# A change to a kernel

A Trainium2 kernel in raw Bass. Each change is traced through the code before it is run; then its result is given, and at the end why.

## The inputs

From the reference program:

~~~python
D_MODEL = 1024
BATCH = 1
SEQ = 1024
DEPTH = 1
CHUNK = 64
HEAD_DIM = 64
EPS = 1e-6
NEG_INF = -1e30
GDN_HEADS = D_MODEL // (2 * HEAD_DIM)
GDN_WIDTH = GDN_HEADS * HEAD_DIM
GDN_CONV = 4
SWA_Q_HEADS = D_MODEL // (2 * HEAD_DIM)
SWA_KV_HEADS = SWA_Q_HEADS // 4
SWA_WIDTH = SWA_Q_HEADS * HEAD_DIM
SWA_KV_WIDTH = SWA_KV_HEADS * HEAD_DIM
SWA_WINDOW = 128
SWA_WIN_CHUNKS = -(-SWA_WINDOW // CHUNK)
REL_BUCKETS = 32
REL_MAX_DIST = 128
MIX_WIDTH = GDN_WIDTH + SWA_WIDTH
IN_SIZES = (GDN_WIDTH, GDN_WIDTH, GDN_WIDTH, GDN_WIDTH, GDN_HEADS, GDN_HEADS, SWA_WIDTH, SWA_KV_WIDTH, SWA_KV_WIDTH)
IN_WIDTH = 4 * GDN_WIDTH + 2 * GDN_HEADS + SWA_WIDTH + 2 * SWA_KV_WIDTH
PEER_HEADS = 8
PEER_NKEYS = 128
PEER_EXPERTS = PEER_NKEYS * PEER_NKEYS
PEER_TOPK = 16
PEER_KEY_HALF = 128
PEER_BLOCK = 128
PLE_DIM = 256
kernel_name = 'hybrid_gdn_swa_peer_block'
_drawn_inputs = setup_inputs
def setup_inputs(seed: int = 0) -> dict:
    key = jax.random.key(seed)
    ks = jax.random.split(key, 21)
    f32 = jnp.float32
    L = DEPTH
    def nrm(k, shape, scale):
        return jax.random.normal(k, shape, f32) * scale
    def gain(k, shape):
        return 1.0 + 0.05 * jax.random.normal(k, shape, f32)
    return {
        'x': nrm(ks[0], (BATCH, SEQ, D_MODEL), 1.0),
        'p': nrm(ks[1], (DEPTH, BATCH, SEQ, PLE_DIM), 1.0),
        'g_mix': gain(ks[2], (L, D_MODEL)),
        'w_in': nrm(ks[3], (L, D_MODEL, IN_WIDTH), D_MODEL ** -0.5),
        'gdn_conv_w': nrm(ks[4], (L, GDN_CONV, 3 * GDN_WIDTH), GDN_CONV ** -0.5),
        'gdn_a_log': jnp.log(jax.random.uniform(ks[5], (L, GDN_HEADS), f32, 1.0, 16.0)),
        'gdn_dt_bias': jnp.log(jnp.expm1(jax.random.uniform(ks[6], (L, GDN_HEADS), f32, 1e-3, 0.1))),
        'gdn_norm_g': gain(ks[7], (L, HEAD_DIM)),
        'swa_q_norm_g': gain(ks[8], (L, HEAD_DIM)),
        'swa_k_norm_g': gain(ks[9], (L, HEAD_DIM)),
        'swa_sinks': nrm(ks[10], (L, SWA_Q_HEADS), 0.5),
        'rel_bias': nrm(ks[11], (REL_BUCKETS, SWA_Q_HEADS), 0.1),
        'w_out': nrm(ks[12], (L, MIX_WIDTH, D_MODEL), MIX_WIDTH ** -0.5),
        'g_ffn': gain(ks[13], (L, D_MODEL)),
        'peer_w_query': nrm(ks[14], (L, D_MODEL, PEER_HEADS * 2 * PEER_KEY_HALF), D_MODEL ** -0.5),
        'peer_sub_keys': nrm(ks[15], (L, 2, PEER_HEADS, PEER_NKEYS, PEER_KEY_HALF), PEER_KEY_HALF ** -0.5),
        'peer_u': nrm(ks[16], (L, PEER_EXPERTS, D_MODEL), D_MODEL ** -0.5),
        'peer_v': nrm(ks[17], (L, PEER_EXPERTS, D_MODEL), 0.3),
        'g_ple': gain(ks[18], (L, D_MODEL)),
        'ple_w_gate': nrm(ks[19], (L, D_MODEL, D_MODEL), D_MODEL ** -0.5),
        'ple_w_proj': nrm(ks[20], (L, PLE_DIM, D_MODEL), PLE_DIM ** -0.5),
    }
def setup_inputs(seed=0):
    import zlib
    import numpy as np
    out = dict(_drawn_inputs(seed))
    spreads = {}
    factors = {'swa_q_norm_g': 5.724,
     'swa_k_norm_g': 5.395,
     'swa_sinks': 8.0,
     'rel_bias': 3.615,
     'g_ple': 6.711}
    for name, (base, spread) in spreads.items():
        noise = np.random.default_rng([zlib.crc32(name.encode()), seed]).standard_normal(out[name].shape)
        drawn = base * np.exp(spread * noise) if base else spread * noise
        out[name] = __import__('jax').numpy.asarray(drawn.astype(out[name].dtype))
    for name, factor in factors.items():
        out[name] = (out[name] * factor).astype(out[name].dtype)
    return out
~~~

## The kernel

This version passes the check below. Parts that the changes do not touch are left out, as marked.

~~~python
from contextlib import ExitStack
import numpy as np
import concourse.bass as bass
from concourse import mybir
ALU = mybir.AluOpType
ACT = mybir.ActivationFunctionType
AX = mybir.AxisListType
F32 = mybir.dt.float32
U32 = mybir.dt.uint32
P = 128
D = 1024
DC = D // P
SEQ = 1024
NT = SEQ // P
# ... lines 15 to 20 left out
TOKW = 2832 - QKV
# ... lines 22 to 28 left out
RELS = 320
PLE = 256
PH = 8
NKEYS = 128
TOPK = 16
NHH = 2 * PH
SLOTS = PH * TOPK
G = 8
NG = SLOTS // G
QCOL = 256
NQ = PH * 2 * 128 // QCOL
# ... lines 40 to 51 stand in the diff
    n = np.abs(rel)
    large = exact + (np.log(np.maximum(n, 1) / exact) / np.log(REL_MAX_DIST / exact) * (half - exact)).astype(np.int32)
    return (rel > 0).astype(np.int32) * half + np.where(n < exact, n, np.minimum(large, half - 1)).astype(np.int32)
def constants():
    c = np.zeros((P, C_ALL), np.float32)
    i = np.arange(P)
    row, col = i[:, None], i[None, :]
# ... lines 59 to 65 left out
    for l in range(LEVELS):
        at = C_LEVEL + l * P
        c[:, at:at + P] = (row >> (l + 1) == col >> (l + 1)) & ((col >> l) & 1 == 1) & ((row >> l) & 1 == 0)
    w = np.arange(WIN)[None, :]
    seen = np.where(row < CHUNK, w < 2 * CHUNK, w >= CHUNK)
# ... lines 71 to 76 stand in the diff
                 swa_sinks, rel_bias, w_out, g_ffn, peer_w_query, peer_sub_keys, peer_u, peer_v, g_ple, ple_w_gate,
# ... lines 78 to 80 left out
    sub_keys, table_u, table_v = peer_sub_keys[0], peer_u[0], peer_v[0]
# ... lines 82 to 86 left out
    with ExitStack() as ctx:
        def signal(name):
            return ctx.enter_context(nc.semaphore(name))
# ... lines 90 to 123 left out
        c_pT_ready = signal("c_pT_ready")
# ... lines 125 to 138 stand in the diff
        v_landed = [signal(f"v_landed{u}") for u in range(G)]
        weights_ready = signal("weights_ready")
        diag_ready = signal("diag_ready")
# ... lines 142 to 145 left out
        vector_front = signal("vector_front")
# ... lines 147 to 197 left out
        scores_ready = signal("scores_ready")
# ... lines 199 to 219 left out
        xb_ready = signal("xb_ready")
        vector_step = signal("vector_step")
        wait_carrier = signal("wait_carrier")
        def sb(where, name, shape, dt=F32):
            return where.enter_context(nc.sbuf_tensor(name, shape, dt))
        bank = [ctx.enter_context(nc.psum_tensor(f"bank{i}", [P, 512], F32)) for i in range(6)]
        acc = ctx.enter_context(nc.psum_tensor("expert_sum", [P, D], F32))
        cst = sb(ctx, "constants", [P, C_ALL])
        ident = cst[:, C_ID:C_ID + P]
# ... lines 229 to 240 left out
        with ExitStack() as a_ctx:
# ... lines 242 to 249 left out
            a_cv = [sb(a_ctx, f"conv_sum{u}", [P, SEQ]) for u in range(2)]
# ... lines 251 to 275 stand in the diff
            vcur = sb(b_ctx, "values_here", [P, P])
        def part(kb, cols):
            return arena[:, int(kb * KB):int(kb * KB) + cols]
# ... lines 279 to 287 left out
        amT = part(37.25, 8 * P).rearrange("p (s n) -> p s n", n=P)
# ... lines 289 to 295 stand in the diff
        nwT, u_sb, v_new, o_inter = knT, part(27.25, GW), part(29.25, GW), part(0, GW)
# ... lines 297 to 302 left out
        h1 = part(11.25, D)
        n2T = part(15.25, D).rearrange("p (c n) -> p c n", n=P)
        h_junk = part(0, D)
        qr = [part(19.25 + u, QCOL) for u in range(2)]
# ... lines 307 to 313 stand in the diff
        ctop = part(7, SLOTS).rearrange("p (h k) -> p h k", k=TOPK)
        cidx = part(7.5, SLOTS).rearrange("p (h k) -> p h k", k=TOPK).bitcast(U32)
        chalf = part(8, SLOTS).rearrange("p (h k) -> p h k", k=TOPK).bitcast(U32)
        chalf_f = part(8.5, 2 * SLOTS).rearrange("p (f s) -> p f s", f=2)
        e_half = part(9.5, 2 * SLOTS).rearrange("p (f s) -> p f s", f=2)
# ... lines 319 to 360 left out
        def _(sp):
# ... lines 362 to 364 left out
            with nc.allow_non_contiguous_dma("vectors of parameters, a few KB, loaded once"):
                sp.dma_start(g_mix_c[:], g_mix[0].rearrange("(c p) -> p c", p=P)).then_inc(g_mix_loaded, 16)
                w_in_v = w_in.rearrange("(c p) n -> p c n", p=P)
                for n in range(3):
                    cols = slice(n * 512, min(n * 512 + 512, TOKW))
# ... lines 370 to 413 left out
            sp.dma_start(bias_t[:], bass.AP(tensor=rel_dram.tensor, offset=WIN - 1 - CHUNK,
                                            ap=[[RELS - 1, P], [P * RELS, NH], [1, WIN]])).then_inc(bias_loaded, 16)
# ... lines 416 to 419 left out
            def experts_store(t):
                sp.wait_ge(h2_ready, (t + 1) * 2)
                sp.dma_start(h2_dram[bass.ds(t * P, P), :], h2_sb[:]).then_inc(h2_stored, 16)
            def front_loads(t):
                at = bass.ds(t * P, P)
                sp.wait_ge(vector_front, t)
                sp.sem_inc(wait_carrier)
                sp.dma_start(qkv_in, conv_dram.rearrange("(c p) n -> p c n", p=P)[:, :, at]).then_inc(qkv_loaded, 16)
                sp.dma_start(tokp, tok_dram[at, :]).then_inc(tok_loaded, 16)
                for i in range(NQ):
# ... lines 430 to 434 left out
                    if i >= 2:
                        sp.wait_ge(query_mm, t * NQ + i - 1)
# ... lines 437 to 444 left out
            sp.wait_ge(vector_front, NT)
            sp.wait_ge(h2_stored, 16 * (NT - 2))
            sp.dma_start(g_ple_b, g_ple.broadcast_to([P, D])).then_inc(c_gain_loaded, 16)
# ... lines 448 to 458 left out
            for u in range(2):
# ... lines 460 to 504 stand in the diff
                return nc.scalar.activation(out_, in_, func, **kw)
# ... lines 506 to 510 left out
            def token_out(t, u, more=True):
                act.wait_ge(a_nT_ready, (t + u + 1) * 2)
                nc.scalar.copy(a_nT[:, :, bass.ds((t + u) * P, P)], a_nTt[u][:]).then_inc(a_nT_copied, 1)
                for n, width in enumerate((512, 512, TOKW - 1024)):
# ... lines 515 to 517 left out
                    nc.scalar.copy(a_tok[u][:, n * 512:n * 512 + width], bank[2 + n][:, 0:width]).then_inc(a_tok_ready, 1)
# ... lines 519 to 530 left out
            def channel_pair(ct):
                for u in range(2):
                    for half in range(2):
                        act.wait_ge(a_channels_mm, (ct + u) * 2 + half + 1)
                        nc.scalar.copy(a_in[u][:, CONV - 1 + half * 512:CONV - 1 + half * 512 + 512],
                                            bank[2 * u + half][:, :]).then_inc(a_in_ready, 1)
# ... lines 537 to 540 left out
            for b in range(4):
                act.wait_ge(keys_T, b + 1)
                half, h0 = b // 2, (b % 2) * 4
                nc.scalar.copy(keysT[:].rearrange("p (h f) n -> p f h n", f=2)[:, half, h0:h0 + 4, :],
                               bank[4 + b % 2][:, :].rearrange("p (h n) -> p h n", n=P)).then_inc(keysT_ready, 1)
            for h in range(NH):
                act.wait_ge(rel_mm, h + 1)
                nc.scalar.copy(rel_rows[:, h, :], bank[4 + h % 2][:, 0:RELS]).then_inc(rel_rows_ready, 1)
# ... lines 549 to 606 left out
            def piece8(t):
# ... lines 608 to 620 left out
                nc.scalar.copy(mixT[:, 0:4, :].rearrange("p s n -> p (s n)"), bank[0][:, :]).then_inc(mix_ready, 1)
# ... lines 622 to 632 left out
            def piece11(t):
                act.wait_ge(av_mm, t + 1)
                nc.scalar.copy(mixT[:, 4:8, :].rearrange("p s n -> p (s n)"), bank[5][:, :]).then_inc(mix_ready, 1)
# ... lines 636 to 639 left out
            def normed_T(t):
                for i in range(2):
                    act.wait_ge(n2_T, 2 * t + i + 1)
                    nc.scalar.copy(n2T[:, 4 * i:4 * i + 4, :].rearrange("p s n -> p (s n)"), bank[2 + i][:, :]).then_inc(n2T_ready, 1)
            def query_pair(t, pair):
                for u in range(2):
                    act.wait_ge(query_mm, NQ * t + 2 * pair + u + 1)
                    nc.scalar.copy(qr[u], bank[4 - u][:, 0:QCOL]).then_inc(qr_ready, 1)
                for u in range(2):
                    act.wait_ge(qr_T, NQ * t + 2 * pair + u + 1)
                    nc.scalar.copy(qrT[u].rearrange("p s n -> p (s n)"),
                                   bank[(5, 2)[u]][:, 0:QCOL]).then_inc(qrT_ready, 1)
                for u in range(2):
                    act.wait_ge(score_mm, NQ * t + 2 * pair + u + 1)
                    at = 2 * (2 * pair + u)
                    nc.scalar.copy(scores[:, at:at + 2, :].rearrange("p s n -> p (s n)"),
                                   bank[u][:, 0:QCOL]).then_inc(scores_ready, 1)
            def piece_gate(t, cols=slice(0, SLOTS)):
                act.wait_ge(gate_arg, 1 if cols.stop == EARLY * G else t + 2)
                f(gate_new[:, cols], gate_new[:, cols], ACT.Exp).then_inc(gate_exp, 1)
            pieces = [lambda t: (piece0(t), piece1(t)), decays_of, lambda t: (piece2(t), piece3(t)),
                      lambda t: (level(t, 1), level(t, 2)), lambda t: (level(t, 3), level(t, 4)), piece6,
                      lambda t: (attention_norm(t), piece8(t)), lambda t: (piece9(t), piece10(t)),
# ... lines 663 to 690 stand in the diff
                else:
# ... lines 692 to 701 left out
            def gate_half(k, n):
                act.wait_ge(h1_mm, 2 * NT + 2 * k + n + 1)
                act.wait_ge(c_gated, k)
# ... lines 705 to 711 stand in the diff
                elif g == NG - 1:
                    pass
# ... lines 714 to 716 left out
                else:
# ... lines 718 to 724 stand in the diff
                gate_half(NT - 1, n)
        @block.tensor
        def _(pe):
            def mm(out_, lhsT, rhs, start=True, stop=True, **kw):
                return nc.tensor.matmul(out_, lhsT, rhs, start=start, stop=stop, **kw)
# ... lines 730 to 739 left out
            def project_tile(t, u):
                first = isinstance(t, int) and t + u == 0
# ... lines 742 to 784 left out
            for h in range(NH):
                if h >= 2:
                    pe.wait_ge(rel_rows_ready, h - 1)
                mm(bank[4 + h % 2][:, 0:RELS], rel_sb[:, h:h + 1].broadcast_to([REL_BUCKETS, P]),
                   cst[0:REL_BUCKETS, C_REL:C_REL + RELS]).then_inc(rel_mm, 1)
# ... lines 790 to 793 left out
            pe.wait_ge(a_in_ready, QKV // P * 2)
# ... lines 795 to 800 stand in the diff
                        last.then_inc(qkv_tok, 1)
# ... lines 802 to 944 left out
            def piece12(t):
                fill(2)
                pe.wait_ge(xb_ready, t + 1)
# ... lines 948 to 953 left out
            def query_pair(t, pair):
                n = NQ * t + 2 * pair
                for u in range(2):
                    fill(1)
                    pe.wait_ge(wq_loaded[u], 8 * (QKV // P) + 16 * (NQ // 2) * t + 16 * pair + 16)
                    for c in range(DC):
                        last = mm(bank[4 - u][:, 0:QCOL], n2T[:, c, :], wq[u][:, c, :], c == 0, c == DC - 1)
                    last.then_inc(query_mm, 1)
                for u in range(2):
                    fill(1)
                    pe.wait_ge(qr_ready, n + u + 1)
                    for s in range(2):
                        last = turn(bank[(5, 2)[u]][:, s * P:s * P + P], qr[u][:, s * P:s * P + P])
                    last.then_inc(qr_T, 1)
                for u in range(2):
                    fill(1)
                    pe.wait_ge(qrT_ready, n + u + 1)
                    pe.wait_ge(scores_ready, n - 1 + u if pair else NQ * t)
                    for s in range(2):
                        last = mm(bank[u][:, s * P:s * P + P], qrT[u][:, s, :], keysT[:, 2 * (2 * pair + u) + s, :])
                    last.then_inc(score_mm, 1)
            pieces = [piece0, piece1, lambda t: (piece2(t), piece3(t)), lambda t: (level(t, 1), level(t, 2)),
                      lambda t: (level(t, 3), level(t, 4)), lambda t: (piece6(t), piece7(t, 0), piece7(t, 1)), piece8,
                      lambda t: (piece9(t), piece10(t)), lambda t: (piece11(t), project_out(1)),
                      lambda t: (piece12(t), query_pair(t, 0)), lambda t: query_pair(t, 1), lambda t: query_pair(t, 2),
                      lambda t: query_pair(t, 3), lambda t: None, lambda t: None]
            def add_h1(t):
                pe.wait_ge(h2_ready, t * 2)
# ... lines 982 to 1011 stand in the diff
# ... lines 1012 to 1014 left out
            def turn_rows(k):
                pe.wait_ge(xb_ready, NT + k + 1)
# ... lines 1017 to 1021 left out
            def gate(k, n):
# ... lines 1023 to 1028 left out
            def project_p(k, n):
                pe.wait_ge(c_pT_ready, k + 1)
                for c in range(PLE // P):
                    last = mm(bank[(5, 2)[n]][:, :], c_pT[:, c, :], wp_sb[:, c, n * 512:n * 512 + 512],
                              c == 0, c == PLE // P - 1)
# ... lines 1034 to 1041 stand in the diff
                if g == NG - 1:
                    turn_p(NT - 1)
                elif g % 2:
                    turn_p(k)
                    turn_rows(k)
                    gate(k, 0)
                elif g:
# ... lines 1049 to 1056 stand in the diff
            for n in range(2):
                gate(NT - 1, n)
        @block.vector
        def _(dve):
            v = nc.vector
            counted = [0]
            def steps(t):
                counted[0] += 1
                return counted[0]
# ... lines 1066 to 1071 left out
            with dve.Fori(0, NT // 2) as pair:
                t = pair * 2
                for u in range(2):
                    dve.wait_ge(row_squares, t + u + 1)
                    mean_to_ms(a_rs[:, u:u + 1], a_ss[:, u:u + 1], D).then_inc(mean_square, 1)
# ... lines 1077 to 1079 left out
                    v.tensor_scalar(a_n[u][:], a_x[u][:], a_rs[:, u:u + 1], None, ALU.mult).then_inc(a_n_ready, 1)
                    for i in range(2):
                        dve.wait_ge(a_turned, (t + u) * 2 + i + 1)
                        v.tensor_tensor(a_nTt[u][:, 4 * i:4 * i + 4, :], bank[i][:, :].rearrange("p (c n) -> p c n", n=P),
                                             per_head(g_mix_c[:, 4 * i:4 * i + 4], 4, P), ALU.mult).then_inc(a_nT_ready, 1)
            dve.wait_ge(taps_loaded, 16 * CONV)
            with dve.Fori(0, QKV // P // 2) as pair:
                ct = pair * 2
                for u in range(2):
                    dve.wait_ge(a_in_ready, (ct + u + 1) * 2)
                    for k in range(CONV):
                        tap = conv_c[:, k, bass.ds(ct + u, 1)]
                        if k == 0:
                            ins = v.tensor_scalar(a_cv[u][:], a_in[u][:, k:k + SEQ], tap, None, ALU.mult)
                        else:
                            dve.wait_ge(a_conv_sum, (ct + u) * CONV + k)
                            ins = v.scalar_tensor_tensor(a_cv[u][:], a_in[u][:, k:k + SEQ], tap, a_cv[u][:], ALU.mult, ALU.add)
                        ins.then_inc(a_conv_sum, 1)
# ... lines 1098 to 1306 left out
            def top16(t, values, tops, indices):
                first = slice(0, 8)
# ... lines 1309 to 1314 left out
                dve.sem_inc(wait_carrier)
# ... lines 1316 to 1320 left out
                dve.sem_inc(wait_carrier)
# ... lines 1322 to 1326 left out
                dve.sem_inc(wait_carrier)
# ... lines 1328 to 1332 left out
                dve.sem_inc(wait_carrier)
# ... lines 1334 to 1337 left out
            def best_pair(t, pair):
                dve.wait_ge(scores_ready, NQ * t + 2 * pair + 2)
                dve.sem_inc(wait_carrier)
# ... lines 1341 to 1343 left out
                for i in both:
                    last = v.tensor_tensor(cand[:, i, :].rearrange("p (a b) -> p a b", b=TOPK),
                                           vtop[:, 2 * i, :].unsqueeze(2).broadcast_to([P, TOPK, TOPK]),
                                           vtop[:, 2 * i + 1, :].unsqueeze(1).broadcast_to([P, TOPK, TOPK]), ALU.add)
                last.then_inc(vector_step, 1)
                dve.wait_ge(vector_step, steps(t))
                dve.sem_inc(wait_carrier)
# ... lines 1351 to 1356 stand in the diff
                for half in range(2):
                    if half == 0:
                        ins = v.tensor_scalar(chalf[:, hs, :], cidx[:, hs, :], 4, None, ALU.logical_shift_right)
                    else:
                        ins = v.tensor_scalar(chalf[:, hs, :], cidx[:, hs, :], TOPK - 1, None, ALU.bitwise_and)
                    ins.then_inc(vector_step, 1)
# ... lines 1363 to 1387 stand in the diff
                dve.wait_ge(gate_exp, 1 if h1 == 2 else t + 2)
                v.reduce_sum(g_sum[:, h0:h1], by_head, AX.X).then_inc(vector_step, 1)
                dve.wait_ge(vector_step, steps(t))
                v.reciprocal(g_inv[:, h0:h1], g_sum[:, h0:h1]).then_inc(vector_step, 1)
                dve.wait_ge(vector_step, steps(t))
                v.tensor_tensor(by_head, by_head, per_head(g_inv[:, h0:h1], h1 - h0, TOPK), ALU.mult).then_inc(signal_done, 1)
            pieces = [lambda t: (piece0(t), piece1(t)), decays_of, lambda t: (piece2(t), piece3(t)),
                      lambda t: (level(t, 1), level(t, 2)), lambda t: (level(t, 3), level(t, 4)),
                      lambda t: (level(t, 5), piece7(t, 0), piece7(t, 1)), lambda t: (attention_norm(t), piece8(t)),
# ... lines 1397 to 1451 stand in the diff
                if q == 1:
                    best_pair(0, 2)
# ... lines 1454 to 1467 stand in the diff
                dve.wait_ge(root, 5 * NT + k + 1)
# ... lines 1469 to 1471 left out
                v.scalar_tensor_tensor(c_n, ple_rows(k), c_rs, g_ple_b, ALU.mult, ALU.mult).then_inc(xb_ready, 1)
# ... lines 1473 to 1475 left out
            def result(k):
# ... lines 1477 to 1479 left out
                for n in range(2):
                    half = slice(n * 512, n * 512 + 512)
                    last = v.tensor_tensor(c_o[k % 2][:, half], c_e[:, half], bank[(5, 2)[n]][:, :], ALU.mult)
                last.then_inc(c_gated, 1)
                dve.wait_ge(c_gated, k + 1)
# ... lines 1485 to 1493 stand in the diff
                    normed_rows(0)
                elif g % 2:
                    if k:
                        result(k - 1)
# ... lines 1498 to 1504 stand in the diff
_INS = ["x", "p", "g_mix", "w_in", "gdn_conv_w", "gdn_a_log", "gdn_dt_bias", "gdn_norm_g", "swa_q_norm_g", "swa_k_norm_g",
# ... lines 1506 to 1520 left out
~~~

## The check

Each version is built for the chip and then run in the instruction-level simulator with its race detector on. The run must end, and the outputs must be finite and agree with the reference within bounds. A version can fail by a data race, a semaphore race, a deadlock, NaN or inf, wrong values, a read of memory that it has not written, or a refusal by the build. The simulator fills memory that was never written with NaN and refuses most reads of bytes that still belong to an earlier tile.

## Change 1, to the kernel above

~~~diff
--- before.py
+++ after.py
@@ -40,12 +40,17 @@
 LEAST = -3.0e38
 NP = NT * NG
 EARLY = 2 * TOPK // G
+B = 64
+NB = P // B
+PAIRS = G // NB
+GP = G // 2
 C_ID, C_TRIL, C_BLOCK, C_ONES, C_CH0, C_CH1 = (P * i for i in range(6))
 C_LEVEL = 6 * P
 C_WIN = C_LEVEL + LEVELS * P
 C_IOTA = C_WIN + WIN
 C_REL = C_IOTA + TOPK
-C_ALL = C_REL + RELS
+C_REP = C_REL + RELS
+C_ALL = C_REP + B
 def t5_bucket(rel):
     half = REL_BUCKETS // 2
     exact = half // 2
@@ -71,6 +76,7 @@
     c[:, C_WIN:C_WIN + WIN] = np.where(seen, 0.0, MASKED)
     c[:, C_IOTA:C_IOTA + TOPK] = np.arange(TOPK)
     rel = np.arange(RELS) - (WIN - 1)
+    c[:, C_REP:C_REP + B] = row % B == col[:, :B]
     c[:REL_BUCKETS, C_REL:C_REL + RELS] = t5_bucket(rel)[None, :] == np.arange(REL_BUCKETS)[:, None]
     return c
 def block_kernel(nc, x, p, g_mix, w_in, gdn_conv_w, gdn_a_log, gdn_dt_bias, gdn_norm_g, swa_q_norm_g, swa_k_norm_g,
@@ -125,14 +131,17 @@
         c_proj_mm = signal("c_proj_mm")
         c_gated = signal("c_gated")
         gelu = signal("gelu")
-        ids_taken = signal("ids_taken")
-        first_ids_ready = signal("first_ids_ready")
-        first_ids_taken = signal("first_ids_taken")
-        inputs_ready = signal("inputs_ready")
+        eid_ready = signal("eid_ready")
+        ids_mm = signal("ids_mm")
+        ids_ready = signal("ids_ready")
+        first_gates = signal("first_gates")
+        gates_mm = signal("gates_mm")
+        gates_out = signal("gates_out")
+        rows_mm = signal("rows_mm")
+        rows_ready = signal("rows_ready")
         h2_stored = signal("h2_stored")
         h1_added = signal("h1_added")
         h2_ready = signal("h2_ready")
-        group_ids_ready = signal("group_ids_ready")
         u_used = signal("u_used")
         u_landed = [signal(f"u_landed{u}") for u in range(G)]
         v_used = signal("v_used")
@@ -251,25 +260,24 @@
             a_out = [sb(a_ctx, f"conv_out{u}", [P, SEQ]) for u in range(2)]
         with ExitStack() as b_ctx:
             KB = 256
-            arena = sb(b_ctx, "arena", [P, 49 * KB + 64])
+            arena = sb(b_ctx, "arena", [P, 45 * KB + 64])
             wq = [sb(b_ctx, f"w_query{u}", [P, DC, QCOL]) for u in range(2)]
             u_ring = sb(b_ctx, "u_rows", [P, G, D])
             v_ring = sb(b_ctx, "v_rows", [P, G, D])
             xb_new = sb(b_ctx, "ffn_in_new", [P, D])
-            xb = sb(b_ctx, "ffn_in", [P, D])
-            diag = sb(b_ctx, "weight_diagonals", [P, G, P])
+            xb = sb(b_ctx, "ffn_in", [P, NB, D])
+            diag = sb(b_ctx, "weight_diagonals", [P, 2, G, B])
             h2_sb = xb_new
             w_out_sb = sb(b_ctx, "w_out_sb", [P, DC, D])
             keysT = sb(b_ctx, "keys_by_channel", [P, NHH, P])
             g_ffn_b = sb(b_ctx, "g_ffn_rows", [P, D])
             eid_new = sb(b_ctx, "expert_id_new", [P, SLOTS])
-            eid = sb(b_ctx, "expert_id", [P, SLOTS], U32)
+            eid = sb(b_ctx, "expert_id", [P, 2, SLOTS], U32)
             gate_new = sb(b_ctx, "gate_new", [P, SLOTS])
-            gate = sb(b_ctx, "gate", [P, SLOTS])
-            hid = sb(b_ctx, "hidden", [P, SLOTS])
-            gel = sb(b_ctx, "gelu", [P, SLOTS])
-            act_w = sb(b_ctx, "expert_weight", [P, SLOTS])
-            ids = sb(b_ctx, "group_ids", [P, 4, G], U32)
+            gate = sb(b_ctx, "gate", [P, 2, SLOTS])
+            hid = sb(b_ctx, "hidden", [P, 2, G])
+            gel = sb(b_ctx, "gelu", [P, 2, G])
+            act_w = sb(b_ctx, "expert_weight", [P, 2, G])
             state = sb(b_ctx, "gdn_state", [P, 4, HD])
             kwin = sb(b_ctx, "key_window", [P, WIN])
             vprev = sb(b_ctx, "values_before", [P, P])
@@ -289,7 +297,7 @@
         square = part(37.25, 8 * P)
         qkT = part(41.25, 8 * P).rearrange("p (s n) -> p s n", n=P)
         gdiag = part(41.25, 8 * P).rearrange("p (s n) -> p s n", n=P)
-        mixT = part(45.25, 8 * P).rearrange("p (s n) -> p s n", n=P)
+        mixT = part(37.25, 8 * P).rearrange("p (s n) -> p s n", n=P)
         invT = part(11.25, 8 * P).rearrange("p (s n) -> p s n", n=P)
         step_x = part(15.25, 8 * P).rearrange("p (s n) -> p s n", n=P)
         inv = decT
@@ -307,7 +315,7 @@
         qrT = [part(21.25 + u, QCOL).rearrange("p (s n) -> p s n", n=P) for u in range(2)]
         scores = part(25.25, NHH * P).rearrange("p (s n) -> p s n", n=P)
         cand = part(33.25, PH * 256).rearrange("p (h n) -> p h n", n=256)
-        onehot = part(41.25, 2 * D).rearrange("p (h k a) -> p h k a", h=PH, k=TOPK)
+        onehot = part(41.25, D).rearrange("p (h k a) -> p h k a", h=PH // 2, k=TOPK)
         vtop = part(4, NHH * TOPK).rearrange("p (s k) -> p s k", k=TOPK)
         itop = part(5, NHH * TOPK).rearrange("p (s k) -> p s k", k=TOPK).bitcast(U32)
         itop_f = part(6, NHH * TOPK).rearrange("p (s k) -> p s k", k=TOPK)
@@ -460,45 +468,32 @@
                 sp.wait_ge(rows_stored[u], 16 * NT)
         @block.gpsimd
         def _(pool):
-            def take_ids(t):
-                pool.wait_ge(vector_front, t + 1)
-                pool.sem_inc(wait_carrier)
-                nc.gpsimd.tensor_copy(eid[:], eid_new[:]).then_inc(ids_taken, 1)
-                pool.wait_ge(ids_taken, t + 1)
+            def id_of(q, j):
+                e, g = divmod(q, NG)
+                return eid[:, e % 2, g * G + j:g * G + j + 1]
             def gather_u(q, pair):
                 if q:
                     pool.wait_ge(u_used, (q - 1) * G + 2 * pair + 2)
                     pool.sem_inc(wait_carrier)
                 for j in range(2 * pair, 2 * pair + 2):
                     nc.gpsimd.indirect_dma_start(
-                        u_ring[:, j, :], None, table_u, bass.IndirectOffsetOnAxis(ids[:, q % 4, j:j + 1], 0)).then_inc(u_landed[j], 16)
+                        u_ring[:, j, :], None, table_u, bass.IndirectOffsetOnAxis(id_of(q, j), 0)).then_inc(u_landed[j], 16)
             def gather_v(q, pair):
                 if q:
-                    pool.wait_ge(v_used, (q - 1) * G + 2 * pair + 2)
+                    pool.wait_ge(v_used, (q - 1) * PAIRS + pair + 1)
                     pool.sem_inc(wait_carrier)
                 for j in range(2 * pair, 2 * pair + 2):
                     nc.gpsimd.indirect_dma_start(
-                        v_ring[:, j, :], None, table_v, bass.IndirectOffsetOnAxis(ids[:, q % 4, j:j + 1], 0)).then_inc(v_landed[j], 16)
-            pool.wait_ge(first_ids_ready, 1)
-            nc.gpsimd.tensor_copy(eid[:, 0:EARLY * G], eid_new[:, 0:EARLY * G]).then_inc(first_ids_taken, 1)
-            pool.wait_ge(first_ids_taken, 1)
+                        v_ring[:, j, :], None, table_v, bass.IndirectOffsetOnAxis(id_of(q, j), 0)).then_inc(v_landed[j], 16)
             for q in range(NP):
                 e, g = divmod(q, NG)
-                late = g == 0 and e > 0
-                if late:
-                    for pair in range(G // 2):
-                        gather_v(q - 1, pair)
-                if late or q == EARLY:
-                    take_ids(e)
-                nc.gpsimd.tensor_copy(ids[:, q % 4, :], eid[:, g * G:g * G + G]).then_inc(group_ids_ready, 1)
-                pool.wait_ge(group_ids_ready, q + 1)
-                pool.sem_inc(wait_carrier)
-                for pair in range(G // 2):
-                    if q and not late:
-                        gather_v(q - 1, pair)
+                if q == 0 or q == EARLY or (e and g == 0):
+                    pool.wait_ge(ids_ready, 1 if q == 0 else e + 2)
+                    pool.sem_inc(wait_carrier)
+                for pair in range(PAIRS):
                     gather_u(q, pair)
-            for pair in range(G // 2):
-                gather_v(NP - 1, pair)
+                for pair in range(PAIRS):
+                    gather_v(q, pair)
         @block.scalar
         def _(act):
             def f(out_, in_, func, **kw):
@@ -663,28 +658,47 @@
                       lambda t: (piece11(t), piece12(t)), lambda t: (normed_T(t), query_pair(t, 0)),
                       lambda t: query_pair(t, 1), lambda t: query_pair(t, 2), lambda t: query_pair(t, 3),
                       lambda t: None, piece_gate]
+            def take_ids(t, n, cols):
+                act.wait_ge(ids_mm, n)
+                nc.scalar.copy(eid[:, t % 2, cols], bank[4][:, cols]).then_inc(ids_ready, 1)
+            def take_gates(t, n, cols):
+                act.wait_ge(gates_mm, n)
+                nc.scalar.copy(gate[:, t % 2, cols], bank[5][:, cols]).then_inc(gates_out, 1)
+            def take_rows(t):
+                for b in range(NB):
+                    if t:
+                        act.wait_ge(u_used, t * SLOTS - NB + b + 1)
+                    for n in range(2):
+                        act.wait_ge(rows_mm, 2 * NB * t + 2 * b + n + 1)
+                        nc.scalar.copy(xb[:, b, n * 512:n * 512 + 512], bank[2 * b + n][:, :]).then_inc(rows_ready, 1)
             def experts(q):
-                cols = (q % NG) * G
-                act.wait_ge(u_used, q * G + G)
-                f(gel[:, cols:cols + G], hid[:, cols:cols + G], ACT.Gelu).then_inc(gelu, 1)
-                act.wait_ge(weights_ready, q + 1)
-                for j in range(G):
-                    if q:
-                        act.wait_ge(v_used, (q - 1) * G + j + 1)
-                    f(diag[:, j, :], ident, ACT.Copy, scale=act_w[:, cols + j:cols + j + 1]).then_inc(diag_ready, 1)
+                for half in range(2):
+                    cols = slice(half * GP, half * GP + GP)
+                    act.wait_ge(u_used, q * G + cols.stop)
+                    f(gel[:, q % 2, cols], hid[:, q % 2, cols], ACT.Gelu).then_inc(gelu, 1)
+            first, rest, whole = slice(0, EARLY * G), slice(EARLY * G, SLOTS), slice(0, SLOTS)
             for piece in pieces[:9]:
                 piece(0)
             normed_T(0)
-            for pair in range(3):
+            for pair in range(4):
                 query_pair(0, pair)
-            piece_gate(0, slice(0, EARLY * G))
-            query_pair(0, 3)
-            for q in range(1, (NT - 1) * NG):
-                experts(q - 1)
+            take_rows(0)
+            piece_gate(0, first)
+            take_ids(0, 1, first)
+            take_gates(0, 1, first)
+            for q in range((NT - 1) * NG):
+                experts(q)
                 if q == 1:
-                    piece_gate(0, slice(EARLY * G, SLOTS))
+                    piece_gate(0, rest)
+                    take_ids(0, 2, rest)
+                    take_gates(0, 2, rest)
                 for i in front_piece(q):
                     pieces[i](q // NG + 1)
+                if q % NG == NG - 2:
+                    take_ids(q // NG + 1, q // NG + 3, whole)
+                    take_gates(q // NG + 1, q // NG + 3, whole)
+                if q % NG == NG - 1:
+                    take_rows(q // NG + 1)
             def gate_norm(k):
                 if k == NT - 1:
                     act.wait_ge(h2_ready, 2 * NT)
@@ -705,7 +719,7 @@
                 f(c_e[:, n * 512:n * 512 + 512], bank[3 + n][:, :], ACT.Sigmoid).then_inc(c_gate, 1)
             act.wait_ge(vector_front, NT)
             for g in range(NG):
-                experts((NT - 1) * NG + g - 1)
+                experts((NT - 1) * NG + g)
                 k = (g - 1) // 2
                 if g == 0:
                     gate_norm(0)
@@ -718,7 +732,6 @@
                     if k + 1 < NT - 1:
                         gate_norm(k + 1)
                     gate_half(k, 1)
-            experts(NP - 1)
             gate_norm(NT - 1)
             gate_T(NT - 1)
             for n in range(2):
@@ -795,6 +808,8 @@
             def piece0(t):
                 pe.wait_ge(vector_front, t)
                 pe.wait_ge(qkv_loaded, (t + 1) * 16)
+                if t:
+                    pe.wait_ge(rows_ready, 2 * NB * t)
                 for c in range(QKV // P):
                     last = turn(bank[c // 4][:, (c % 4) * P:(c % 4) * P + P], qkv_in[:, c, :])
                     if c % 4 == 3:
@@ -982,30 +997,65 @@
                 for n in range(2):
                     last = mm(acc[:, n * 512:n * 512 + 512], ident, h1[:, n * 512:n * 512 + 512], True, False)
                 last.then_inc(h1_added, 1)
+            def to_pairs(dst, src, cols):
+                for b in range(NB):
+                    for s in range(NB):
+                        last = mm(dst[s * B:s * B + B, cols.start + b:cols.stop:NB], ident[:, b * B:b * B + B],
+                                  src[:, cols.start + s:cols.stop:NB])
+                return last
+            def ids_to_pairs(n, cols):
+                pe.wait_ge(eid_ready, n)
+                to_pairs(bank[4], eid_new, cols).then_inc(ids_mm, 1)
+            def gates_to_pairs(cols):
+                to_pairs(bank[5], gate_new, cols).then_inc(gates_mm, 1)
+            def rows_to_pairs(t):
+                pe.wait_ge(xb_ready, t + 1)
+                pe.wait_ge(scores_ready, NQ * (t + 1))
+                for b in range(NB):
+                    for n in range(2):
+                        for s in range(NB):
+                            last = mm(bank[2 * b + n][s * B:s * B + B, :], ident[:, b * B:b * B + B],
+                                      xb_new[:, n * 512:n * 512 + 512])
+                        last.then_inc(rows_mm, 1)
             def expert_slots(q):
                 t, g = divmod(q, NG)
                 if g == 0:
                     add_h1(t)
-                for j in range(G):
-                    pe.wait_ge(v_landed[j], (q + 1) * 16)
-                    pe.wait_ge(diag_ready, q * G + j + 1)
+                for pair in range(PAIRS):
+                    for b in range(NB):
+                        pe.wait_ge(v_landed[pair * NB + b], (q + 1) * 16)
+                    pe.wait_ge(diag_ready, 2 * q + (pair * NB) // GP + 1)
                     for n in range(2):
-                        last = mm(acc[:, n * 512:n * 512 + 512], diag[:, j, :], v_ring[:, j, n * 512:n * 512 + 512],
-                                  False, g == NG - 1 and j == G - 1)
+                        for b in range(NB):
+                            last = mm(acc[b * B:b * B + B, n * 512:n * 512 + 512], diag[:, q % 2, pair * NB + b, :],
+                                      v_ring[:, pair * NB + b, n * 512:n * 512 + 512], False,
+                                      g == NG - 1 and pair == PAIRS - 1)
                     last.then_inc(v_used, 1)
-                    yield
-            slots = iter(())
             def fill(n):
-                for _ in range(n):
-                    next(slots, None)
+                pass
             pe.wait_ge(rel_rows_ready, NH)
+            first, rest, whole = slice(0, EARLY * G), slice(EARLY * G, SLOTS), slice(0, SLOTS)
             for piece in pieces:
                 piece(0)
-            for q in range(1, (NT - 1) * NG):
-                slots = expert_slots(q - 1)
+            rows_to_pairs(0)
+            ids_to_pairs(1, first)
+            pe.wait_ge(first_gates, 1)
+            gates_to_pairs(first)
+            for q in range((NT - 1) * NG):
+                t = q // NG + 1
                 for i in front_piece(q):
-                    pieces[i](q // NG + 1)
-                fill(G)
+                    pieces[i](t)
+                if q == 1:
+                    ids_to_pairs(3, rest)
+                    pe.wait_ge(vector_front, 1)
+                    gates_to_pairs(rest)
+                if q % NG == NG - 2:
+                    ids_to_pairs(2 * t + 3, whole)
+                    pe.wait_ge(vector_front, t + 1)
+                    gates_to_pairs(whole)
+                if q % NG == NG - 1:
+                    rows_to_pairs(t)
+                expert_slots(q)
             def turn_p(k):
                 pe.wait_ge(rows_in[k % 2], ple_loaded(k))
                 pe.wait_ge(c_gated, k)
@@ -1034,8 +1084,6 @@
                 last.then_inc(c_proj_mm, 1)
             pe.wait_ge(vector_front, NT)
             for g in range(NG):
-                slots = expert_slots((NT - 1) * NG + g - 1)
-                fill(G)
                 if g == 1:
                     pe.wait_ge(c_w_loaded, 32)
                 k = (g - 1) // 2
@@ -1049,8 +1097,7 @@
                     project_p(k, 0)
                     project_p(k, 1)
                     gate(k, 1)
-            slots = expert_slots(NP - 1)
-            fill(G)
+                expert_slots((NT - 1) * NG + g)
             for n in range(2):
                 project_p(NT - 1, n)
             turn_rows(NT - 1)
@@ -1351,6 +1398,7 @@
                 top16(t, [cand[:, i, :] for i in both], [ctop[:, i, :] for i in both], [cidx[:, i, :] for i in both])
             def pick(t, h0, nh):
                 hs, cols = slice(h0, h0 + nh), slice(h0 * TOPK, (h0 + nh) * TOPK)
+                fill(2)
                 key_numbers = itop_f[:, 2 * h0:2 * (h0 + nh), :]
                 v.tensor_copy(key_numbers, itop[:, 2 * h0:2 * (h0 + nh), :]).then_inc(vector_step, 1)
                 dve.wait_ge(vector_step, steps(t))
@@ -1363,25 +1411,26 @@
                     dve.wait_ge(vector_step, steps(t))
                     v.tensor_copy(chalf_f[:, half, cols], chalf[:, hs, :].rearrange("p h k -> p (h k)")).then_inc(vector_step, 1)
                     dve.wait_ge(vector_step, steps(t))
-                    v.tensor_tensor(onehot[:, hs].rearrange("p h k a -> p (h k) a"),
+                    v.tensor_tensor(onehot[:, 0:nh].rearrange("p h k a -> p (h k) a"),
                                     cst[:, C_IOTA:C_IOTA + TOPK].unsqueeze(1).broadcast_to([P, nh * TOPK, TOPK]),
                                     chalf_f[:, half, cols].unsqueeze(2).broadcast_to([P, nh * TOPK, TOPK]),
                                     ALU.is_equal).then_inc(vector_step, 1)
                     dve.wait_ge(vector_step, steps(t))
                     by_half = key_numbers.rearrange("p (h f) k -> p f h k", f=2)[:, half]
-                    v.tensor_tensor(onehot[:, hs], onehot[:, hs], by_half.unsqueeze(2).broadcast_to([P, nh, TOPK, TOPK]),
+                    v.tensor_tensor(onehot[:, 0:nh], onehot[:, 0:nh], by_half.unsqueeze(2).broadcast_to([P, nh, TOPK, TOPK]),
                                     ALU.mult).then_inc(vector_step, 1)
                     dve.wait_ge(vector_step, steps(t))
-                    v.reduce_sum(e_half[:, half, cols], onehot[:, hs].rearrange("p h k a -> p (h k) a"),
+                    v.reduce_sum(e_half[:, half, cols], onehot[:, 0:nh].rearrange("p h k a -> p (h k) a"),
                                  AX.X).then_inc(vector_step, 1)
                     dve.wait_ge(vector_step, steps(t))
-                dve.wait_ge(ids_taken, t)
+                if t:
+                    dve.wait_ge(ids_mm, t + 1)
                 ins = v.scalar_tensor_tensor(eid_new[:, cols], e_half[:, 0, cols], float(NKEYS), e_half[:, 1, cols],
                                              ALU.mult, ALU.add)
-                ins.then_inc(first_ids_ready if h0 == 0 else vector_step, 1)
-                if h0:
-                    dve.wait_ge(vector_step, steps(t))
+                ins.then_inc(eid_ready, 1)
             def gates(t, h0, h1, signal_done):
+                if t:
+                    dve.wait_ge(gates_mm, t + 1)
                 by_head = gate_new[:, h0 * TOPK:h1 * TOPK].rearrange("p (h k) -> p h k", k=TOPK)
                 v.tensor_tensor(by_head, ctop[:, h0:h1, :], ctop[:, h0:h1, 0:1].broadcast_to([P, h1 - h0, TOPK]),
                                 ALU.subtract).then_inc(gate_arg, 1)
@@ -1397,55 +1446,54 @@
                       lambda t: (piece9(t), piece10(t)), lambda t: (residual(t, 0), residual(t, 1), piece12(t)),
                       lambda t: None, lambda t: best_pair(t, 0), lambda t: best_pair(t, 1), lambda t: best_pair(t, 2),
                       lambda t: (best_pair(t, 3), pick(t, 0, 4)), lambda t: (pick(t, 4, 4), gates(t, 0, PH, vector_front))]
-            def publish(t):
-                dve.wait_ge(vector_front, t + 1)
-                dve.wait_ge(u_used, t * SLOTS)
-                v.tensor_copy(xb[:], xb_new[:]).then_inc(inputs_ready, 1)
-                dve.wait_ge(inputs_ready, t + 1)
-            def publish_gate(t):
-                dve.wait_ge(weights_ready, t * NG)
-                v.tensor_copy(gate[:], gate_new[:]).then_inc(vector_step, 1)
-                dve.wait_ge(vector_step, steps(t))
-            def expert_weights(q):
-                cols = slice((q % NG) * G, (q % NG) * G + G)
-                dve.wait_ge(gelu, q + 1)
-                v.tensor_tensor(act_w[:, cols], gel[:, cols], gate[:, cols], ALU.mult).then_inc(weights_ready, 1)
+            def expert_weights(q, half):
+                e, g = divmod(q, NG)
+                cols = slice(half * GP, half * GP + GP)
+                dve.wait_ge(gelu, 2 * q + half + 1)
+                v.tensor_tensor(act_w[:, q % 2, cols], gel[:, q % 2, cols], gate[:, e % 2, g * G + cols.start:g * G + cols.stop],
+                                ALU.mult).then_inc(weights_ready, 1)
+                dve.wait_ge(weights_ready, 2 * q + half + 1)
+                if q >= 2:
+                    dve.wait_ge(v_used, (q - 2) * PAIRS + (half + 1) * PAIRS // 2)
+                v.tensor_tensor(diag[:, q % 2, cols, :], cst[:, C_REP:C_REP + B].unsqueeze(1).broadcast_to([P, GP, B]),
+                                act_w[:, q % 2, cols].unsqueeze(2).broadcast_to([P, GP, B]), ALU.mult).then_inc(diag_ready, 1)
             def expert_dots(q):
+                e, g = divmod(q, NG)
+                if g == 0:
+                    dve.wait_ge(gates_out, e + 2 if e else 1)
+                if q == EARLY:
+                    dve.wait_ge(gates_out, 2)
                 for j in range(G):
+                    if g == 0 and j < NB:
+                        dve.wait_ge(rows_ready, 2 * NB * e + 2 * j + 2)
                     dve.wait_ge(u_landed[j], (q + 1) * 16)
-                    col = (q % NG) * G + j
-                    v.tensor_tensor_reduce(u_ring[:, j, :], u_ring[:, j, :], xb[:], 1.0, 0.0, ALU.mult, ALU.add,
-                                           hid[:, col:col + 1]).then_inc(u_used, 1)
-                    yield
-            dots = iter(())
+                    v.tensor_tensor_reduce(u_ring[:, j, :], u_ring[:, j, :], xb[:, j % NB, :], 1.0, 0.0, ALU.mult, ALU.add,
+                                           hid[:, q % 2, j:j + 1]).then_inc(u_used, 1)
+            def second_half(q):
+                yield
+                expert_weights(q, 1)
+                yield
+            pending = iter(())
             def fill(n):
                 for _ in range(n):
-                    next(dots, None)
+                    next(pending, None)
             def experts_out(t):
-                dve.wait_ge(v_used, (t + 1) * SLOTS)
+                dve.wait_ge(v_used, (t + 1) * SLOTS // NB)
+                if t < NT - 1:
+                    dve.wait_ge(rows_mm, 2 * NB * (t + 2))
                 for n in range(2):
                     v.tensor_copy(h2_sb[:, n * 512:n * 512 + 512], acc[:, n * 512:n * 512 + 512]).then_inc(h2_ready, 1)
-            def begin(q):
-                fill(2)
-                if q:
-                    expert_weights(q - 1)
-                e, g = divmod(q, NG)
-                if e and g == 0:
-                    publish_gate(e)
-                if e and g == 1:
-                    experts_out(e - 1)
             for piece in pieces[:10]:
                 piece(0)
             best_pair(0, 0)
             pick(0, 0, 2)
-            gates(0, 0, 2, vector_step)
-            dve.wait_ge(vector_step, steps(0))
-            v.tensor_copy(xb[:], xb_new[:])
-            v.tensor_copy(gate[:, 0:EARLY * G], gate_new[:, 0:EARLY * G]).then_inc(vector_step, 1)
-            dve.wait_ge(vector_step, steps(0))
+            gates(0, 0, 2, first_gates)
             for q in range((NT - 1) * NG):
-                dots = expert_dots(q)
-                begin(q)
+                expert_dots(q)
+                expert_weights(q, 0)
+                pending = second_half(q)
+                if q and q % NG == 0:
+                    experts_out(q // NG - 1)
                 if q == 0:
                     best_pair(0, 1)
                     pick(0, 2, 2)
@@ -1454,14 +1502,9 @@
                     best_pair(0, 3)
                     pick(0, 4, 4)
                     gates(0, 2, PH, vector_front)
-                    dve.wait_ge(vector_front, 1)
-                    v.tensor_copy(gate[:, EARLY * G:SLOTS], gate_new[:, EARLY * G:SLOTS]).then_inc(inputs_ready, 1)
-                    dve.wait_ge(inputs_ready, 1)
                 for i in front_piece(q):
                     pieces[i](q // NG + 1)
-                fill(G)
-                if q % NG == NG - 1:
-                    publish(q // NG + 1)
+                fill(2)
             def normed_rows(k):
                 dve.wait_ge(row_squares, 2 * NT + k + 1)
                 mean_to_ms(c_rs, c_ss, D).then_inc(mean_square, 1)
@@ -1485,9 +1528,11 @@
                 v.tensor_tensor(c_o[k % 2], c_o[k % 2], ple_rows(k), ALU.add).then_inc(c_out_ready, 1)
             for g in range(NG):
                 q = (NT - 1) * NG + g
-                dots = expert_dots(q)
-                begin(q)
-                fill(G)
+                expert_dots(q)
+                expert_weights(q, 0)
+                if g == 0:
+                    experts_out(NT - 2)
+                expert_weights(q, 1)
                 k = (g - 1) // 2
                 if g == 0:
                     dve.wait_ge(c_gain_loaded, 16)
@@ -1498,7 +1543,6 @@
                     take_pT(k)
                 elif k + 1 < NT - 1:
                     normed_rows(k + 1)
-            expert_weights(NP - 1)
             experts_out(NT - 1)
             normed_rows(NT - 1)
             result(NT - 1)
~~~

### Trace

1. Hunks in order.
- Constants: `B=64, NB=2, PAIRS=4, GP=4`, and a `C_REP` block of 64 columns.
- Semaphores: the id/input ones are replaced by `eid_ready, ids_mm, ids_ready, first_gates, gates_mm, gates_out, rows_mm, rows_ready`.
- SBUF: arena 49 to 45 KB; `xb` doubled; `diag` [2,8,64]; `eid`, `gate` doubled; `hid`, `gel`, `act_w` [2,8]; `ids` gone.
- Views: `mixT` moves to 37.25; `onehot` is halved.
- Pool: gathers read `eid` directly; `gather_v(q)` follows `gather_u(q)`.
- ACT: `take_ids` (bank 4), `take_gates` (bank 5), `take_rows` (banks 0-3); gelu by halves.
- PE: `piece0` wait, `to_pairs`, `rows_to_pairs`, new `expert_slots`, empty `fill`.
- DVE: `pick`, `gates`, `expert_weights` building `diag`, `expert_dots`, `experts_out`, loop order.

2. Space, per partition: arena -4096 bytes, `xb` +4096, `diag` 0, `eid` +512, `gate` +512, three small tiles 3*(16-128)*4 = -1344, `ids` -128, constants +256. The net is -192 bytes.

3. Is the pair layout right? `to_pairs` writes partition s*64+m, column start+b+2i, from `src[b*64+m, start+s+2i]`. Column j therefore holds token (j%2)*64 + p%64 and slot 2*(j//2) + p//64. `rows_to_pairs` puts row b*64+m at both s, and the dot uses `xb[:, j % NB, :]`, which agrees. `C_REP` is `row % B == col`, so `diag[p,j,m]` is the weight where p%64 = m. The matmul into `acc[b*B:b*B+B]` then sums both slots of token b*64+m, with j = pair*2+b. Sixteen groups of four pairs cover 128 slots.

4. PSUM rules. Outputs start at partition 0 or 64, with 64 columns of stationary operand, and stay in one bank (512 fp32). The Trainium skill's PSUM page says `first_mm` clears bits and not data, so packed `start=True` writes in banks 4 and 5 keep their neighbours' values, and nothing there accumulates. `add_h1` sets the bits of both `acc` banks for all partitions, so later `start=False` writes add.

5. Id counts. Tile 0 calls `pick` three times, so `eid_ready` reaches 3; each later tile adds 2, giving 2t+3: 5 at t=1, 17 at t=7. PE waits 1, 3, 2t+3. `ids_mm` is 1, 2, then t+2; `take_ids` waits 1, 2, t+2. `pick(t)` waits `ids_mm` t+1, the previous tile's copy. Pool waits 1, 2 at q=4, e+2 afterwards; all match. Gates count alike, with `gates(1)` waiting `gates_mm` 2.

6. Can startup stall? DVE runs `best_pair(0,0)`, `pick(0,0,2)`, then `gates` waits `gate_exp` 1. ACT reaches `piece_gate` after four query pairs and `take_rows(0)`, which needs `rows_mm` 4. PE reaches `rows_to_pairs(0)` with `xb_ready` 1 and `scores_ready` 8. No DVE gate is needed there, so the chain moves; PE then waits `first_gates` 1, which that `gates` call raises.

7. q=1. DVE's `gates(0,2,PH,...)` needs `gate_exp` 2. ACT issues it after `experts(1)`, which needs `u_used` 16; `expert_dots(1)` gives that before the gates. PE's `ids_to_pairs(3, rest)` waits `eid_ready` 3 from the same DVE trip. Could its write to bank 4 meet ACT still reading the first ids? PE has passed `expert_slots(0)`, whose `v_landed` depends on Pool's wait for `ids_ready` 1. Bank 5 is closed likewise by `gates_out` 1 before DVE's dots and then `diag_ready`.

8. Ring counts. `gather_v(q, pair)` waits `(q-1)*4+pair+1`: at q=16, pair 3, 64, the last pair of q=15. DVE writes `diag[q%2]` half 0 after `v_used` 4(q-2)+2 and half 1 after 4(q-2)+4; those are exactly the readers. PE waits `diag_ready` 2q+1 for pairs 0 and 1 and 2q+2 for pairs 2 and 3. The reuse of `act_w[q%2]` is ordered through `v_used(q-2)`, `gather_v(q-1)`, `gather_u(q)` and `u_landed(q)`. `hid` and `gel` are covered by the gelu waits.

9. Does `pending` lose a half? `second_half` yields once before its work, so `fill(2)` runs `expert_weights(q,1)`. Pieces that call `fill`, `pick` among them, run it early, and the final `fill(2)` completes it otherwise. It waits gelu 2q+2, which ACT issues before its pieces of q, so no cycle arises.

10. Tile turn, q=14, 15, 16. At q=14 PE waits `eid_ready` 5 and `vector_front` 2; these need DVE's final piece no later than that trip. `front_piece` is left out, so the slot of piece 14 cannot be read; fifteen pieces over sixteen groups allow index 14. At q=15 `rows_to_pairs(1)` writes banks 0-3 after `scores_ready` 16, and earlier reads of banks 2 and 3 closed by `qr_ready` and `qrT_ready`. `take_rows(1)` waits `u_used` 127 for b=0 and 128 for b=1, the last users of each row block. At q=16 DVE waits `rows_ready` 6 and 8, which ACT has raised to 8. `experts_out(0)` waits `v_used` 64 and `rows_mm` 8; PE's q=15 supplies both before it needs `h2_ready` 2 in `add_h1(1)`.

11. `xb_new` doubles as `h2_sb`. The row matmuls read it and `experts_out(t)` overwrites it after `rows_mm` 4(t+2). For tile 1, `piece12(1)` follows DVE's wait on `rows_ready` 4, so the first read is finished.

12. Banks after the transfers. `piece0(t)` waits `rows_ready` 4t, and for t >= 2 ACT's strict FIFO puts `take_ids` and `take_gates` of tile t-1 before the last of those increments. For tile 0, `rows_ready` 4 comes earlier than those copies. `piece0` uses banks 0-2 only; the later writers of banks 4 and 5 are in left-out lines. ACT's own tile-1 pieces follow its copies in the queue, which makes an ordering through them plausible but unseen.

13. `mixT` now spans 37.25-41.25, over `square`, `amT` and the upper part of `cand`. `cand` is written after scores, which follow the projection reading `mixT`. `square` and `amT` look finished before ACT copies the transposed output, but their accesses are left out. `onehot` with nh=4 is 1024 columns, ending at 45.25, the arena's end; each `reduce_sum` is awaited before reuse.

14. Step counts: `pick` loses one increment and one wait together; `gates` with `first_gates` and the removed copies also drop in pairs, so `vector_step` still matches.

15. Tail. At g=0 DVE waits `gates_out` 9 and rows up to 32, then `experts_out(6)` with `rows_mm` 32. At g=3 `diag` needs `v_used` of q=113, which PE finishes at g=1 before turning rows again. `turn_p(1)` waits `c_gated` 1 from `result(0)`, reached without PE's g=3 slots. The last `experts_out(7)` wants `v_used` 512 = 128*4.

16. No printed line gives a fault. The riskiest new access is the overwrite of `xb_new` after the row matmuls, closed by `dve.wait_ge(rows_mm, 2 * NB * (t + 2))`. What remains open is the left-out tenancy of the arena near 37.25 and above 45.25, and the piece schedule. The forecast is a pass.

Verdict before the run: it passes the check (chance of passing: 71 in 100).

### Result

The version passed the check. It also gave the right result on a Trainium2 chip.

## Why change 1 passed

A near version failed with a data race:

~~~text
PsumBankConflict: PSUM bank conflict (core 0): PE WRITE(bank4) and the earlier Activation READ(bank4) both use PSUM bank 4, partitions 0-31, and nothing orders them: the earlier instruction is Activation instruction #192 and engine PE is only synchronized with Activation instructions through #191.
Prior Instruction I-9009 : ACT TensorCopy wait:S[ids_mm]>=1 out=[dt.uint32@expert_id_set:[[256, 128], [1, 32]]] in=[dt.float32@bank4_set:[[512, 128], [1, 32]]]  update:S[ids_ready]++1
[cut]
~~~

From that version to this one:

~~~diff
--- before.py
+++ after.py
@@ -664,5 +664,5 @@
             def take_gates(t, n, cols):
                 act.wait_ge(gates_mm, n)
-                nc.scalar.copy(gate[:, t % 2, cols], bank[4][:, SLOTS + cols.start:SLOTS + cols.stop]).then_inc(gates_out, 1)
+                nc.scalar.copy(gate[:, t % 2, cols], bank[5][:, cols]).then_inc(gates_out, 1)
             def take_rows(t):
                 for b in range(NB):
@@ -809,4 +809,6 @@
                 pe.wait_ge(vector_front, t)
                 pe.wait_ge(qkv_loaded, (t + 1) * 16)
+                if t:
+                    pe.wait_ge(rows_ready, 2 * NB * t)
                 for c in range(QKV // P):
                     last = turn(bank[c // 4][:, (c % 4) * P:(c % 4) * P + P], qkv_in[:, c, :])
@@ -999,12 +1001,12 @@
                 for b in range(NB):
                     for s in range(NB):
-                        last = mm(bank[4][s * B:s * B + B, dst + cols.start + b:dst + cols.stop:NB], ident[:, b * B:b * B + B],
+                        last = mm(dst[s * B:s * B + B, cols.start + b:cols.stop:NB], ident[:, b * B:b * B + B],
                                   src[:, cols.start + s:cols.stop:NB])
                 return last
             def ids_to_pairs(n, cols):
                 pe.wait_ge(eid_ready, n)
-                to_pairs(0, eid_new, cols).then_inc(ids_mm, 1)
+                to_pairs(bank[4], eid_new, cols).then_inc(ids_mm, 1)
             def gates_to_pairs(cols):
-                to_pairs(SLOTS, gate_new, cols).then_inc(gates_mm, 1)
+                to_pairs(bank[5], gate_new, cols).then_inc(gates_mm, 1)
             def rows_to_pairs(t):
                 pe.wait_ge(xb_ready, t + 1)
~~~

Splitting the two transfers over two banks keeps this right. PE issues `ids_to_pairs(1, first)`, waits only `pe.wait_ge(first_gates, 1)`, then issues `gates_to_pairs(first)`. `first_gates` comes from DVE after `gate_exp`, which ACT raises in `piece_gate`, one queue position before `take_ids(0, 1, first)`. Nothing on PE therefore says that ACT has finished reading the ids. In the passing version that is harmless: the ids stand in `bank[4]`, the gates go to `bank[5]`.

The near version put both in `bank[4]`, the gates at an offset of `SLOTS`. Its message names ACT #192, waiting `ids_mm` at 1 and writing 32 columns of `expert_id_set`, which is the first `take_ids`; PE knew ACT only through #191, likely the `Exp`. The PE write is not named in the cut message; likely `gates_to_pairs(first)`. Disjoint columns do not help: the Trainium skill's PSUM page says to guard by bank and quadrant, and the message says the same.

Later rewrites are ordered. `ids_to_pairs(3, rest)` follows `expert_slots(0)`, whose `v_landed` descends from Pool's wait on `ids_ready`; bank 5 is closed by `gates_out`, then `diag_ready`. The near version on the chip: not run.

The trace in hindsight. The forecast was right. Step 7 came nearest: it closed the rewrites of banks 4 and 5 through `v_landed` and `diag_ready`. No step set `gates_to_pairs(first)` against ACT's first id copy, the pair on which the near version failed, and step 16 named `xb_new` as the riskiest access instead.

Step 12 is false in "the later writers of banks 4 and 5 are in left-out lines": the printed `query_pair` writes `bank[4 - u]` and `bank[(5, 2)[u]]`, and `project_p` writes bank 5. Step 8 is inexact in "`hid` and `gel` are covered by the gelu waits": that holds for `hid`, but the reuse of `gel` is ordered by DVE's `weights_ready` wait, which comes before the later dots whose `u_used` ACT waits for.

The other numbers recount correctly. Step 10 rested on the left-out `front_piece`, step 12 on unseen ordering, step 13 on left-out arena accesses; the pass settles these doubts for this build.

To carry over. When a change passes two results through PSUM from PE to ACT, check whether PE's second write waits for ACT's read of the first. If it does not, the two need an order such as that wait, or different banks or quadrants, since disjoint columns of one bank and quadrant still conflict.
